# A change to a kernel

A Trainium2 kernel in Tile. Each change is traced through the code before it is run; then its result is given, and at the end why.

## The inputs

From the reference program:

~~~python
D_MODEL = 1024
BATCH = 1
SEQ = 1024
DEPTH = 1
ML_WIDTH = D_MODEL
ML_HEADS = 4
ML_HEAD_DIM = ML_WIDTH // ML_HEADS
ML_CHUNK = 128
CONV_WIDTH = 5
DA_WIDTH = D_MODEL
DA_HEADS = 8
DA_V_DIM = DA_WIDTH // DA_HEADS
DA_QK_DIM = DA_V_DIM // 2
Q_BLOCK = 128
ROPE_THETA = 10000.0
NORM_EPS = 1e-6
SEG_SIZES = (ML_WIDTH,) * 5 + (4 * ML_HEADS,) + (DA_WIDTH,) * 4 + (D_MODEL,) * 2
PROJ_WIDTH = sum(SEG_SIZES)
kernel_name = "hybrid_mlstm_diffattn_gated_block"
_drawn_inputs = setup_inputs
def setup_inputs(seed: int = 0) -> dict:
    key = jax.random.key(seed)
    ks = jax.random.split(key, 14)
    f32 = jnp.float32
    x = jax.random.normal(ks[0], (BATCH, SEQ, D_MODEL), f32)
    positions = (jnp.arange(SEQ, dtype=jnp.int32)[None, :]
                 + jax.random.randint(ks[1], (BATCH, 1), 0, 1024, dtype=jnp.int32))
    norm_g = 1.0 + 0.02 * jax.random.normal(ks[2], (DEPTH, D_MODEL), f32)
    w_in = jax.random.normal(ks[3], (DEPTH, D_MODEL, PROJ_WIDTH), f32) * D_MODEL ** -0.5
    zeros_h = jnp.zeros((ML_HEADS,), f32)
    f_off = jnp.linspace(3.0, 6.0, ML_HEADS, dtype=f32)
    gate_offsets = jnp.stack([zeros_h, f_off, zeros_h, f_off])
    ml_gate_b = 0.1 * jax.random.normal(ks[4], (DEPTH, 4, ML_HEADS), f32) + gate_offsets[None]
    ml_conv_w = jax.random.normal(ks[5], (DEPTH, CONV_WIDTH, 2 * ML_WIDTH), f32) * CONV_WIDTH ** -0.5
    ml_norm_g = 1.0 + 0.02 * jax.random.normal(ks[6], (DEPTH, ML_HEADS, ML_HEAD_DIM), f32)
    da_lambda = 0.1 * jax.random.normal(ks[7], (DEPTH, 4, DA_QK_DIM), f32)
    da_subln_g = 1.0 + 0.02 * jax.random.normal(ks[8], (DEPTH, DA_V_DIM), f32)
    gate_b = 0.02 * jax.random.normal(ks[9], (DEPTH, 2, D_MODEL), f32)
    w_branch_a = jax.random.normal(ks[10], (DEPTH, ML_WIDTH, D_MODEL), f32) * ML_WIDTH ** -0.5
    w_branch_b = jax.random.normal(ks[11], (DEPTH, DA_WIDTH, D_MODEL), f32) * DA_WIDTH ** -0.5
    w_out = jax.random.normal(ks[12], (DEPTH, D_MODEL, D_MODEL), f32) * D_MODEL ** -0.5
    final_g = 1.0 + 0.02 * jax.random.normal(ks[13], (D_MODEL,), f32)
    return {"x": x, "positions": positions, "norm_g": norm_g, "w_in": w_in,
            "ml_gate_b": ml_gate_b, "ml_conv_w": ml_conv_w, "ml_norm_g": ml_norm_g,
            "da_lambda": da_lambda, "da_subln_g": da_subln_g, "gate_b": gate_b,
            "w_branch_a": w_branch_a, "w_branch_b": w_branch_b, "w_out": w_out,
            "final_g": final_g}
def setup_inputs(seed=0):
    import zlib
    import numpy as np
    out = dict(_drawn_inputs(seed))
    spreads = {}
    factors = {'norm_g': 4.497, 'ml_norm_g': 8.0, 'da_subln_g': 8.0, 'gate_b': 8.0, 'final_g': 2.741}
    for name, (base, spread) in spreads.items():
        noise = np.random.default_rng([zlib.crc32(name.encode()), seed]).standard_normal(out[name].shape)
        drawn = base * np.exp(spread * noise) if base else spread * noise
        out[name] = __import__('jax').numpy.asarray(drawn.astype(out[name].dtype))
    for name, factor in factors.items():
        out[name] = (out[name] * factor).astype(out[name].dtype)
    return out
~~~

## The kernel

This version passes the check below. Parts that the changes do not touch are left out, as marked.

~~~python
import numpy as np
import concourse.bass as bass
import concourse.tile as tile
from concourse import mybir
from concourse.masks import make_identity
F32 = mybir.dt.float32
F32R = mybir.dt.float32r
I32 = mybir.dt.int32
AF = mybir.ActivationFunctionType
ALU = mybir.AluOpType
AX = mybir.AxisListType
S = 1024
D = 1024
EPS = 1e-6
NH_A, DH = 4, 256
NH_B = 8
# ... lines 17 to 20 left out
OFF = dict(aq=0, ak=1024, av=2048, ao=3072, az=4096, ag=5120, bq=5136, bk=6160, bv=7184, bz=8208, ga=9232, gb=10256)
# ... lines 22 to 29 left out
FILL = (1, 0, 0, 0, 0, 0, 0, 3)
MM = 0.214
TP = 0.109
LAG = dict(Th=2.2, Sh=3.2, PVh=3.7, Mh=8.1, Fh=5.0, qk=14.0, T=6.8, PV=3.7, M=4.5, F=0.4, TTh=1.9, TT=3.2, POh=1.6,
           PO=1.7, Wh=0.3, W=2.0, STh=2.1, ST=4.9, th=1.8, t=4.1, aq=9.0, outh=6.6, out=14.0, G=18.9)
class Unit:
    __slots__ = ("cost", "fn", "keys", "tag", "hold", "name", "after", "lane")
    def __init__(self, cost, fn, keys=(), tag=None, hold=0.0, name=None, after=(), lane=0):
        self.cost, self.fn, self.keys = cost, fn, keys
        self.tag, self.hold, self.name, self.after, self.lane = tag, hold, name, after, lane
def wide(t):
    return t.rearrange("p k e -> p (k e)").rearrange("p (k e) -> p k e", e=256)
class Weaver:
    def __init__(self):
        self.now, self.free, self.ends, self.banks, self.out, self.coming = 0.0, {}, {}, {}, [], set()
    def ready(self, u):
        t = 0.0
        for n, d in u.after:
            t = max(t, self.ends.get(n, INF if n in self.coming else 0.0) + d)
        if u.tag:
            held = sorted(self.free.get(u.tag, []))
            n = self.banks.get(u.tag, 1)
            if len(held) >= n:
                t = max(t, held[-n])
        return t
    def put(self, u):
        self.now = max(self.now, self.ready(u)) + u.cost
        if u.tag:
            self.free[u.tag] = (self.free.get(u.tag, []) + [self.now + u.hold])[-8:]
        if u.name:
            self.ends[u.name] = self.now
        self.out.append(u)
    def add(self, *units):
        for u in units:
            self.put(u)
    def weave(self, *lists):
        lanes = {}
        for i, un in enumerate(lists):
            total, c = sum(u.cost for u in un) or 1.0, 0.0
            for u in un:
                lanes.setdefault((i, u.lane), []).append((c / total, u))
                c += u.cost
        self.coming = {u.name for un in lists for u in un if u.name}
        heads = list(lanes.values())
        while heads:
            best = min(heads, key=lambda l: (max(self.ready(l[0][1]), self.now), l[0][0]))
            u = best.pop(0)[1]
            self.put(u)
            self.coming.discard(u.name)
            heads = [l for l in heads if l]
class Block:
    def __init__(self, tc, A):
        self.tc, self.nc, self.A = tc, tc.nc, A
        nc = self.nc
# ... lines 84 to 90 stand in the diff
        self.gc = {}
    def mm(self, out, pairs):
        n = len(pairs)
        for i, (l, r) in enumerate(pairs):
            self.t.matmul(out, lhsT=l, rhs=r, start=(i == 0), stop=(i == n - 1))
    def tr(self, out, in_):
        k = in_.shape[0]
        self.t.transpose(out, in_, self.ident[0:k, 0:k])
    def rsqrt(self, pool, ssq, scale, bias, name, bufs=1):
        shp = list(ssq.shape)
        t = lambda n: pool.tile(shp, F32, name=f"{name}_{n}", tag=f"rsq{n}{shp[1]}", bufs=bufs)
        val, y, w = t("v"), t("y"), t("w")
        if isinstance(bias, float):
            self.v.tensor_scalar(out=val, in0=ssq, scalar1=scale, scalar2=bias, op0=ALU.mult, op1=ALU.add)
        else:
            self.v.scalar_tensor_tensor(out=val, in0=ssq, scalar=scale, in1=bias, op0=ALU.mult, op1=ALU.add)
        self.p.tensor_tensor(out=y, in0=val, in1=self.mhalf[:, 0:shp[1]], op=ALU.pow)
        self.v.tensor_tensor(out=w, in0=y, in1=y, op=ALU.mult)
        self.v.tensor_tensor(out=w, in0=w, in1=val, op=ALU.mult)
        self.v.tensor_scalar(out=w, in0=w, scalar1=-0.5, scalar2=1.5, op0=ALU.mult, op1=ALU.add)
        self.v.tensor_tensor(out=y, in0=y, in1=w, op=ALU.mult)
        return y
    def col_src(self, key):
        kind = key[0]
        if kind == "w_in":
            return self.A["w_in"][0][:, key[1]:key[1] + 128]
        return self.A[kind][0][:, key[1]:key[1] + 128]
    def load_raw(self, key):
        if key in self.raws:
            return self.raws[key]
        raw = self.wpool.tile([128, 8, 128], F32, name="raw", tag="raw")
        if key[0] == "ag":
            src = self.A["w_in"][0][:, OFF["ag"]:OFF["ag"] + 16]
            self.q.dma_start(out=raw[:, :, 0:16], in_=src.rearrange("(k p) e -> p k e", p=128))
        elif key[0] in ("av", "bv"):
            o = OFF[key[0]] + 256 * key[1]
            src = self.A["w_in"][0][512 * key[2]:512 * key[2] + 512, o:o + 256]
            self.q.dma_start(out=wide(raw), in_=src.rearrange("(k p) e -> p k e", p=128))
        else:
# ... lines 130 to 136 stand in the diff
        if key[0] == "sw":
            return self.load_form(key)
        wH = self.wpool.tile([128, 8, 128], F32R, name="wH", tag="wH")
        wL = self.wpool.tile([128, 8, 128], F32R, name="wL", tag="wL")
        wHf = wH.bitcast(F32)
        if key[0] == "rope":
            _, h, half = key
            for i, seg in enumerate(("bq", "bk")):
                raw = self.load_raw(("w_in", OFF[seg] + h * 128))
                src = raw.rearrange("p k (j t i) -> p k j t i", j=2, t=2)[:, :, :, half, :]
                c = slice(64 * i, 64 * i + 64)
                vw = lambda x: x[:, :, c].rearrange("p k (j i) -> p k j i", j=2)
                self.a.copy(vw(wH), src)
                self.p.tensor_tensor(out=vw(wL), in0=src, in1=vw(wHf), op=ALU.subtract)
        elif key[0] == "ag":
            raw = self.load_raw(key)[:, :, 0:16]
            self.p.memset(wHf[:, :, 16:32], 0.0)
            self.a.copy(wH[:, :, 0:16], raw)
            self.p.tensor_tensor(out=wH[:, :, 32:48], in0=raw, in1=wHf[:, :, 0:16], op=ALU.subtract)
            del self.raws[key]
        else:
            raw = self.load_raw(key)
            self.a.copy(wH, raw)
            if self.opening or self.ml:
                for k in range(8):
                    self.p.tensor_tensor(out=wL[:, k], in0=raw[:, k], in1=wHf[:, k], op=ALU.subtract)
            else:
# ... lines 164 to 169 stand in the diff
        self.praws[p] = raws = []
        for seg, i in self.pairs[p]:
            pool = self.wpool if p % 2 == 0 else self.s0
            t = pool.tile([128, 8, 128], F32, name="raw", tag="raw", **({} if p % 2 == 0 else dict(bufs=2)))
            o = OFF[seg] + 128 * i
            self.q.dma_start(out=t, in_=self.A["w_in"][0][:, o:o + 128].rearrange("(k p) e -> p k e", p=128))
            raws.append(t)
    def load_form(self, key):
        _, p, f = key
        a, g = self.a, self.p
        self.pair_raws(p)
        if f == 0:
            self.pair_raws(p + 1)
        r1, r2 = self.praws[p]
        tag = "wH" if (7 * p + f) % 2 == 0 else "wL"
        t = self.wpool.tile([128, 8, 128], F32R, name=tag, tag=tag)
        H, Lo = t[:, 0:4], t[:, 4:8]
        lo, hi = slice(0, 4), slice(4, 8)
        tmp = lambda n: self.s0.tile([128, 4, 128], F32, name=n, tag=n, bufs=1)
        sub = lambda out, x, y: g.tensor_tensor(out=out, in0=x, in1=y, op=ALU.subtract)
        if f == 0:
            src = r1[:, lo]
        elif f == 1:
            self.s1f, self.s2f = tmp("s1f"), tmp("s2f")
            g.tensor_tensor(out=self.s1f, in0=r2[:, lo], in1=r2[:, hi], op=ALU.add)
            sub(self.s2f, self.s1f, r1[:, lo])
            src = self.s2f
        elif f == 2:
            src = tmp("s3f")
            sub(src, r1[:, lo], r2[:, lo])
        elif f == 3:
            src = self.s1f
        elif f == 4:
            src = r1[:, hi]
        elif f == 5:
# ... lines 205 to 211 left out
        self.wt[key] = (H, Lo)
    def pair_units(self, p, sink):
        v, a = self.v, self.a
        B = lambda half, o: (self.hH[half][:, o:o + 4], self.hL[half][:, o:o + 4])
        T = lambda i: (self.TH[i], self.TL[i])
# ... lines 217 to 275 left out
    def conv_sink(self, seg, n):
        v, a, p, box = self.v, self.a, self.p, {}
        def sink(i, j, ps, rest):
# ... lines 279 to 284 left out
            got.append(j)
# ... lines 286 to 289 left out
            y = self.big("y")[:, 0:S]
            for half in range(2):
                o = half * 512
                at = lambda x: self.cd[x][2 * n + i][:, o:o + 512]
                acc = self.bank("T")
                th = self.s0.tile([128, 512], F32, name="tz", tag="tz", bufs=2)
                a.mul(acc, raw[:, o:o + 512], w(0))
                for x in range(1, 5):
                    v.scalar_tensor_tensor(out=acc, in0=raw[:, o + x:o + x + 512], scalar=w(x), in1=acc, op0=ALU.mult, op1=ALU.add)
                a.activation(out=th, in_=acc, func=AF.Tanh, scale=0.5)
                yh, H = y[:, o:o + 512], raw[:, o:o + 512]
                v.scalar_tensor_tensor(out=yh, in0=th, scalar=1.0, in1=acc, op0=ALU.add, op1=ALU.mult)
                if seg == "ak":
                    self.q.dma_start(out=at("ak"), in_=yh)
                a.copy(H.bitcast(F32R), yh)
                self.q.dma_start(out=at(seg + "H"), in_=H)
                lo = th if seg == "ak" else yh
                p.tensor_tensor(out=lo.bitcast(F32R), in0=yh, in1=H, op=ALU.subtract)
                self.q.dma_start(out=at(seg + "L"), in_=lo)
        return sink
    def run(self, units):
        order = []
        for u in units:
            for k in u.keys:
                if k not in order:
                    order.append(k)
        last = {}
        for i, u in enumerate(units):
            for k in u.keys:
                last[k] = i
        nxt = 0
        for i, u in enumerate(units):
            if u.keys:
                need = max(order.index(k) for k in u.keys) + 1
                room = lambda k: sum(1 if x[0] == "sw" else 2 for x in self.wt) + (1 if k[0] == "sw" else 2) <= 6
                ahead = lambda k: nxt < need or nxt <= need + (4 if k[0] == "sw" else 1) and room(k)
# ... lines 326 to 332 stand in the diff
                if last[k] == i:
                    del self.wt[k]
    PIECES = 8
    def proj(self, key, half, done, H=None, name=None):
        box = {}
        step = 24 // self.PIECES
        def piece(i):
            if i == 0:
                box["ps"] = self.psA.tile([128, 512], F32, name="pj", tag="pj", bufs=2)
            ps, (wH, wL) = box["ps"], self.wt[key]
            rows = H or (lambda k: (self.hH[half][:, k, :], self.hL[half][:, k, :]))
            for n in range(i * step, (i + 1) * step):
                k, m = self.terms.get((key, half, n // 3), n // 3), n % 3
                rH, rL = rows(k)
                l, r = ((wH, rH), (wH, rL), (wL, rH))[m]
                self.t.matmul(ps, lhsT=l[:, k, :], rhs=r, start=(n == 0), stop=(n == 23))
            if i == self.PIECES - 1:
                done(ps)
        un = [Unit(MM * step, lambda i=i: piece(i), (key,)) for i in range(self.PIECES)]
        un[-1].name = name
        return un
    def v_units(self, seg, n, done, after=(), order=(0, 1, 2, 3)):
        box = {}
        def piece(s2, g):
            if g == 0:
                box["ps"] = self.psA.tile([128, 2, 256], F32, name="pj", tag="pj", bufs=2)
            ps = box["ps"]
            i, kh, k0 = g // 4, (g // 2) % 2, 2 * (g % 2)
            wH, wL = (wide(x) for x in self.wt[(seg, n, kh)])
            s = 2 * s2 + i
            c = slice((s % 4) * 128, (s % 4) * 128 + 128)
            for k in range(k0, k0 + 2):
                hH, hL = (x[s // 4][:, 4 * kh + k, c] for x in (self.hH, self.hL))
                for m, (l, r) in enumerate(((hH, wH), (hL, wH), (hH, wL))):
                    self.t.matmul(ps[:, i, :], lhsT=l, rhs=r[:, k, :], start=(kh == 0 and k == 0 and m == 0),
                                  stop=(kh == 1 and k == 3 and m == 2))
            if g == 7:
                done(s2, ps)
        return [Unit(6 * TP, lambda s2=s2, g=g: piece(s2, g), ((seg, n, (g // 2) % 2),), after=after)
                for s2 in order for g in range(8)]
# ... lines 373 to 407 left out
    def load_x(self, pool, half):
        if half == 0:
            self.xs = []
        for i in range(4 * half, 4 * half + 4):
            t = pool.tile([128, D], F32, name=f"x{i}", tag=f"x{i}")
            self.q.dma_start(out=t, in_=self.A["x"][0][i * 128:(i + 1) * 128, :])
            self.xs.append(t)
# ... lines 415 to 495 left out
    def angles(self):
# ... lines 497 to 525 left out
        for src in (cs, sn):
            rep = self.big("rep")[:, 0:S].rearrange("p (k a b) -> p k a b", k=8, a=4)
            v.tensor_copy(rep, src.unsqueeze(2).broadcast_to([128, 8, 4, 32]))
            self.reps.append(rep)
    def tables(self, i, g):
        if g == 0:
            n = ("cosT", "sinT")[i]
            setattr(self, n, self.tab.tile([128, S], F32, name=n, tag=n))
# ... lines 534 to 538 left out
    def ml_gates(self):
# ... lines 540 to 649 left out
                    self.tr(ps[:, 64 * i:64 * i + 64], src[:, i * 128:(i + 1) * 128])
                dst = cp.tile([128, 4 * NC, NB, 2], F32, name="gc_" + nm)
                for i in range(NB):
                    v.tensor_copy(dst[:, :, i, :].rearrange("p r d -> p d r"),
                                  ps[:, 64 * i:64 * i + 64].rearrange("p (d r) -> p d r", d=2)[:, :, 0:4 * NC])
                self.gc[nm] = dst
            ps = self.bank("T")
            self.tr(ps[:, 0:64], X["dcb"])
            self.dec = cp.tile([128, 2, 32], F32, name="dec128")
            v.tensor_copy(self.dec.rearrange("p d r -> p (d r)"), ps[:, 0:64])
        mm = [Unit(8 * MM, lambda h=h, i=i: products(h, i), (("ag",),)) for h in range(2) for i in range(2)]
        mm[-1].name = "gates"
        return [Unit(0.0, load)], mm, [Unit(0.2, chain, name="chain", after=(("gates", 17.0),)),
                                       Unit(0.1, weights, name="weights", after=(("chain", 5.0),)),
                                       Unit(1.0, columns, after=(("weights", 5.0),))]
    def gate_units(self, seg, i):
        key = ("w_in", OFF[seg] + 128 * i)
        idx = (0 if seg == "ga" else 8) + i
        def done(half, ps):
            t = self.wpool.tile([128, 512], F32, name="gt", tag="gt")
            self.a.activation(out=t, in_=ps, func=AF.Tanh, scale=0.5, bias=self.gbh[:, idx:idx + 1])
            (self.a if self.opening else self.q).dma_start(out=self.tg[seg][i][:, half * 512:(half + 1) * 512], in_=t)
        return sum((self.proj(key, half, lambda ps, half=half: done(half, ps)) for half in range(2)), [])
    def da_proj(self, h, st):
        A, v, a, p, q = self.A, self.v, self.a, self.p, self.q
        w1 = self.w1
        fb = lambda x: x.bitcast(F32)
        kA, kB = ("rope", h, 0), ("rope", h, 1)
        def first(half, pa):
            c = slice(half * 512, (half + 1) * 512)
            m = [w1.tile([128, 512], F32, name=f"m{i}", tag=f"m{i}", bufs=1) for i in range(2)]
            st["m"] = m
            v.tensor_tensor(out=m[0], in0=pa, in1=self.cosT[:, c], op=ALU.mult)
            v.tensor_tensor(out=m[1], in0=pa, in1=self.sinT[:, c], op=ALU.mult)
        def second(half, pb):
# ... lines 685 to 693 stand in the diff
            v.tensor_tensor(out=fb(hl[:, 3]), in0=pb, in1=self.cosT[:, c], op=ALU.mult)
            p.tensor_tensor(out=m[0], in0=m[0], in1=fb(hl[:, 2]), op=ALU.subtract)
            p.tensor_tensor(out=m[1], in0=fb(hl[:, 3]), in1=m[1], op=ALU.add)
            for i in range(2):
                a.copy(hl[:, i, :], m[i])
                p.tensor_tensor(out=hl[:, 2 + i, :], in0=m[i], in1=fb(hl[:, i, :]), op=ALU.subtract)
# ... lines 700 to 709 stand in the diff
            a.activation(out=g, in_=ps, func=AF.Tanh, scale=0.5)
            v.scalar_tensor_tensor(out=g, in0=g, scalar=1.0, in1=ps, op0=ALU.add, op1=ALU.mult)
        qk = []
        for half in range(2):
            qk += self.proj(kA, half, lambda ps, half=half: first(half, ps))
# ... lines 715 to 721 stand in the diff
        def done(s2, ps):
            for i, st in enumerate(sts):
                if s2 == 0:
                    st["v"] = tuple(w1.tile([128, 8, 128], F32R, name=f"v{x}", tag=f"v{x}", bufs=3) for x in "HL")
                vH, vL = (x[:, 2 * s2:2 * s2 + 2, :] for x in st["v"])
                src = ps[:, :, 128 * i:128 * i + 128]
                a.copy(vH, src)
                v.tensor_tensor(out=vL, in0=src, in1=vH.bitcast(F32), op=ALU.subtract)
        return self.v_units("bv", n, done, ((("PV", 2 * n - 2, 3, 1), 0.0),))
    def da_parts(self, h, st):
        v, a, p, q, w1 = self.v, self.a, self.p, self.q, self.w1
        def scores(t, j):
            if t == 0 and j == 0:
                st["Z"] = w1.tile([128, 2, 8], F32, name="Z", tag="Z", bufs=2)
                st["ms"] = w1.tile([128, 8], F32, name="ms", tag="ms", bufs=2)
                st["att"] = w1.tile([128, S], F32, name="att", tag="att", bufs=1)
            qH, qL = st["q", t // 4]
            c = slice((t % 4) * 128, (t % 4) * 128 + 128)
            Z = st["Z"]
            ps = self.bank("S", (128, S))
            for x, first in ((qH, True), (qL, False)):
                for kh in range(2):
                    o = slice(kh * 512, (kh + 1) * 512)
                    self.t.matmul(ps[:, o], lhsT=x[:, j, c], rhs=st["k"][:, j, o], start=first, stop=not first)
            nm = w1.tile([128, 1], F32, name="nm", tag="nm", bufs=3)
            v.tensor_reduce(out=nm, in_=ps, axis=AX.X, op=ALU.max, negate=True)
            e = w1.tile([128, S], F32, name=f"e{j}", tag=f"e{j}", bufs=2 if j == 0 else 1)
            a.activation(out=e, in_=ps, func=AF.Exp, bias=nm[:, 0:1], accum_out=Z[:, j, t:t + 1])
            st["e", j] = e
            if j == 1:
                e0 = st["e", 0]
                r = w1.tile([128, 1], F32, name="r", tag="r", bufs=1)
                v.reciprocal(out=r, in_=Z[:, 1, t:t + 1])
                v.tensor_scalar(out=r, in0=r, scalar1=Z[:, 0, t:t + 1], scalar2=self.nlam[:, 0:1], op0=ALU.mult, op1=ALU.mult)
                v.scalar_tensor_tensor(out=e0, in0=e, scalar=r[:, 0:1], in1=e0, op0=ALU.mult, op1=ALU.add)
                st["p", t] = e0
        def transposes(t, g):
            pt = st["p", t]
            s = slice((t % 2) * 128, (t % 2) * 128 + 128)
            if t % 2 == 0:
                st["pT", t // 2, g] = (w1.tile([128, 4, 256], F32R, name="pH", tag="pH", bufs=2),
                                       w1.tile([128, 4, 256], F32R, name="pL", tag="pL", bufs=2))
# ... lines 764 to 781 left out
        def squares(t2):
# ... lines 783 to 790 left out
            if t2 == 3:
                zz = w1.tile([128, 8], F32, name="zz", tag="zz", bufs=1)
                Z0 = st["Z"][:, 0, :]
                v.scalar_tensor_tensor(out=zz, in0=Z0, scalar=EPS, in1=Z0, op0=ALU.mult, op1=ALU.mult)
                rs = self.rsqrt(w1, st["ms"], 1.0 / 128.0, zz, "rb")
# ... lines 796 to 800 left out
        def finish():
            rs = st["rs"]
            ps = self.bank("PV")
            self.tr(ps[0:8, 0:128], rs)
            rb = w1.tile([128, 512], F32, name="rb", tag="rb", bufs=1)
            rows = rb[0:8, 0:128]
            a.copy(rows, ps[0:8, 0:128])
            st["rsd"] = dr = self.dram.tile([8, 128], F32, name="rsd", tag="rsd", bufs=2)
            q.dma_start(out=dr, in_=rows)
            st["rb"] = rb
            spread(0)
        def spread(half):
            src = st["rsd"][4 * half:4 * half + 4].rearrange("(o t) c -> o (t c)", o=1).broadcast_to([128, 512])
            q.dma_start(out=st["rb"], in_=src)
        def scale(half):
            g = st["g", half]
            v.scalar_tensor_tensor(out=g, in0=g, scalar=self.subln, in1=st["rb"], op0=ALU.mult, op1=ALU.mult)
            q.dma_start(out=self.yb[h][:, half * 512:(half + 1) * 512], in_=g)
            if half == 0:
                st["rb"] = w1.tile([128, 512], F32, name="rb", tag="rb", bufs=1)
                spread(1)
        return dict(
            S=lambda t, j: Unit(4 * MM, lambda: scores(t, j), tag="S", hold=LAG["Sh"], name=("S", h, t, j), after=((("qk", h), LAG["qk"]),)),
            T=lambda t, g: Unit(4 * TP, lambda: transposes(t, g), tag="T", hold=LAG["Th"], name=("T", h, t, g),
                                after=((("S", h, t, 1), LAG["T"]),)),
            PV=lambda t2, g: Unit(12 * TP, lambda: pv(t2, g), tag="PV" if g == 0 else None, hold=LAG["PVh"], name=("PV", h, t2, g),
                                  after=((("T", h, 2 * t2 + 1, g), LAG["PV"]),)),
            M=lambda t2: Unit(2 * TP, lambda: squares(t2), tag="PV", hold=LAG["Mh"], name=("M", h, t2),
                              after=((("PV", h, t2, 1), LAG["M"]), (("z", h if t2 == 3 else -1), 0.0))),
            G=lambda half: Unit(0.0, lambda: scale(half), name=("G", h, half)),
            F=lambda: Unit(TP, finish, tag="PV", hold=LAG["Fh"], after=((("M", h, 3), LAG["F"]),)))
    @staticmethod
    def da_cycle(cur, prev, t):
        before = cur if t > 0 else prev
        un = []
        if cur:
            un.append(cur["S"](t, 0))
# ... lines 838 to 845 stand in the diff
            un += [own["PV"](pair, 0), own["PV"](pair, 1)]
        if before:
            un.append(before["T"]((t - 1) % 8, 0))
        if cur:
            un.append(cur["S"](t, 1))
        if prev and t == 3:
            un.append(prev["F"]())
        if before:
            un.append(before["T"]((t - 1) % 8, 1))
        return un
    def ml_head(self, n, st):
        v, a, p, q, w2 = self.v, self.a, self.p, self.q, self.w2
        gc = self.gc
        row = lambda c: n * NC + c
        loc = {}
        low = lambda out, x, hi: v.tensor_tensor(out=out, in0=x, in1=hi.bitcast(F32), op=ALU.subtract)
        def load_k(c):
            x = loc["ak", c] = w2.tile([128, 2, L], F32, name="akf", tag=f"kf{c}", bufs=1)
            for i in range(2):
                q.dma_start(out=x[:, i], in_=self.cd["ak"][2 * n + i][:, c * L:(c + 1) * L])
        def load_parts(seg, c):
            st[seg, c] = tuple(w2.tile([128, 2, L], F32R, name=seg + y, tag=f"{seg}{y}{c}", bufs=1) for y in "HL")
            for x, y in zip(st[seg, c], "HL"):
                for i in range(2):
                    q.dma_start(out=x[:, i].bitcast(F32), in_=self.cd[seg + y][2 * n + i][:, c * L:(c + 1) * L])
        def load_gb(c):
            for d in range(2):
                t = loc["gb", d, c] = w2.tile([128, L], F32, name="gb", tag=f"gb{d}{c}", bufs=1)
                q.dma_start(out=t, in_=self.gg[d, row(c):row(c) + 1, :].broadcast_to([128, L]))
        def vv(c, ps):
            k = c if n % 2 == 0 else (2, 1, 0, 4)[c]
            H, Lo = st["v", c] = tuple(w2.tile([128, NB, DH + 2], F32R, name=f"v{y}", tag=f"v{y}{k}", bufs=1) for y in "HL")
            p.memset(H[:, :, DH:DH + 2].bitcast(F32), 1.0)
            p.memset(Lo[:, :, DH:DH + 2].bitcast(F32), 0.0)
            a.copy(H[:, :, 0:DH], ps)
            low(Lo[:, :, 0:DH], ps, H[:, :, 0:DH])
# ... lines 882 to 902 left out
        def state(c, d, i):
# ... lines 904 to 906 left out
            prev = loc.get(("C", d, c))
            if i == 0:
                loc["C", d, to] = prev if d == 0 and prev is not None else \
                    w2.tile([128, 2, DH + 2], F32, name=f"C{d}", tag=f"C{d}", bufs=1 if d == 0 else 3)
            C = loc["C", d, to]
# ... lines 912 to 917 left out
            if prev is None:
                v.tensor_copy(C[:, i, :], ps[:, 0:DH + 2])
            else:
                v.scalar_tensor_tensor(out=C[:, i, :], in0=prev[:, i, :], scalar=self.dec[:, d, row(c):row(c) + 1],
                                       in1=ps[:, 0:DH + 2], op0=ALU.mult, op1=ALU.add)
        def split(c):
            for d in range(2):
                if (d, c) in ((0, 0), (1, NC - 1)):
                    continue
                C = loc["C", d, c]
# ... lines 928 to 932 left out
        def scores(tt):
            c, b = tt // NB, tt % NB
            ts = slice(b * 128, b * 128 + 128)
            (qH, qL), (kH, kL) = st["aq", c], st["ak", c]
            S_ps = self.bank("SS")
            pairs = []
            for i in range(2):
                pairs += [(qH[:, i, ts], kH[:, i, :]), (qH[:, i, ts], kL[:, i, :]), (qL[:, i, ts], kH[:, i, :])]
# ... lines 941 to 943 left out
            for d in range(2):
# ... lines 945 to 952 left out
                Ws.append(W)
            loc["S", tt] = (Ws, den)
        def t_tile(tt):
# ... lines 956 to 959 left out
            st["h"].append(w2.tile([128, DH], F32, name="hm", tag="hm", bufs=12))
            ts = slice(b * 128, b * 128 + 128)
            qH, qL = st["aq", c]
            dirs = [d for d in range(2) if (c > 0 if d == 0 else c < NC - 1)]
            inter = self.bank("I", (128, 2, 512))
            for d in dirs:
                CH, CL = loc["CS", d]
                pairs = []
                for i in range(2):
                    pairs += [(qH[:, i, ts], CH[:, i, :]), (qH[:, i, ts], CL[:, i, :]), (qL[:, i, ts], CH[:, i, :])]
# ... lines 970 to 1034 left out
        do = lambda f, *x: Unit(0.0, lambda: f(*x))
        step = lambda f: lambda *x: [do(f, *x)]
        return dict(k=step(load_k), HL=lambda c: [do(load_parts, seg, c) for seg in ("ak", "aq")], gb=step(load_gb),
                    v=self.v_units("av", n, vv, order=(3, 2, 1, 0)), weigh=step(weigh),
                    state=lambda c, d: [do(state, c, d, i) for i in range(2)], split=step(split), S=step(scores),
                    I=step(t_tile), T=step(transposes), P=step(pv), scale=step(scale), g=step(load_g),
                    O=lambda half: [do(out, i, half) for i in range(2)])
    def ml_units(self, heads, gates):
        x, un = heads[0], []
# ... lines 1044 to 1054 left out
        prev = None
        for n, x in enumerate(heads):
# ... lines 1057 to 1061 left out
            for t in range(8):
                y, u = (x, t - 1) if t else (prev, 7)
# ... lines 1064 to 1074 left out
                if prev and t in (1, 2):
                    un += prev["scale"](4 * t - 4)
                if y:
                    un += y["P"](u)
                if prev and t in (2, 3):
                    un += prev["O"](t - 2)[0:1]
# ... lines 1081 to 1088 left out
                if prev and t in (1, 2):
                    un += prev["scale"](4 * t - 2)
                m = share[t][1] // 2
                fill(m)
                if prev and t in (2, 3):
                    un += prev["O"](t - 2)[1:2]
                fill(share[t][1] - m)
                if prev and t in (0, 2):
                    un += prev["g"](t // 2)
# ... lines 1098 to 1100 left out
            prev = x
        m = len(other) // 2
        un += prev["T"](7) + other[:m] + prev["g"](0) + prev["P"](7) + other[m:] + prev["scale"](0) + prev["scale"](2)
        return un, prev["O"](0) + prev["g"](1) + prev["scale"](4) + prev["scale"](6) + prev["O"](1)
# ... lines 1105 to 1112 left out
        pool, bufs = {"yb": (self.wy, 16), "mb": (self.wy, 8), "r": (self.wr, 16)}[which]
        return pool.tile([128, S], dt, name="sl_" + which, tag=which, bufs=bufs)
    def mix_units(self, seg, st):
# ... lines 1116 to 1137 left out
        un = []
        for i in range(8):
            un.append(Unit(0.0, lambda i=i: start(i)))
# ... lines 1141 to 1204 left out
        un = [Unit(0.0, begin), Unit(0.0, lambda: load(0))]
# ... lines 1206 to 1209 left out
    def build(self):
        tc = self.tc
        opened = {}
        def enter(name, attr, **k):
            def f():
                cm = tc.tile_pool(name=name, bufs=1, reuse_waits="tile", **k)
                setattr(self, "_" + attr, cm.__enter__())
                setattr(self, attr, _Late(self, "_" + attr))
                opened[name] = cm
            setattr(self, attr, _Late(self, "_" + attr))
            return Unit(0.0, f)
        def banks(name, **b):
            e = enter(name, "psB", space=bass.MemoryType.PSUM)
            return Unit(0.0, lambda: (setattr(self, "banks", b), e.fn()))
        def leave(*names):
            return Unit(0.0, lambda: [opened.pop(name).__exit__(None, None, None) for name in names])
        do = lambda f, cost=0.0: Unit(cost, f)
        pool = lambda *x, **k: tc.tile_pool(*x, **k)
        with pool(name="const", bufs=1) as self.const, \
# ... lines 1229 to 1232 left out
            def keep(*engines):
                def f():
                    if kept:
                        kept.pop().__exit__(None, None, None)
                    if engines:
                        kept.append(tc.manual_schedule(engines=set(engines)))
# ... lines 1239 to 1246 left out
            for n in range(NH_A):
                for i, seg in enumerate(("ak", "aq")):
                    self.pairs.append(((seg, 2 * n), (seg, 2 * n + 1)))
                    sinks.append(self.conv_sink(seg, n))
                    self.pairs.append((("ao", 2 * n + i), ("az", 2 * n + i)))
                    sinks.append(self.oz_sink(2 * n + i))
# ... lines 1253 to 1257 left out
            fill = lambda m: sum((self.gate_units(*gq.pop(0)) for _ in range(m)), [])
            def begin():
# ... lines 1260 to 1264 left out
                self.load_small(self.p0)
                self.load_raw(keys[0])
                self.load_x(self.p0, 1)
                self.load_raw(keys[1])
                self.load_rest(self.p0)
                self.norm_gain()
            sts = [dict() for _ in range(NH_B)]
            stm = [dict() for _ in range(NH_A)]
            st3 = {}
            w = Weaver()
            w.add(enter("h", "hpool"), enter("tab", "tab", side="right"), enter("tf", "tf", side="right"),
                  enter("p0", "p0", side="right"), banks("ps0", T=6), keep(E.PE, E.Activation, E.DVE, E.Pool), do(begin))
            k = self.PIECES
            g0, g1, g2, g3 = (fill(1) for _ in range(4))
            for i, n in enumerate((0, 4, 1, 5, 2, 6, 3, 7)):
                self.terms[g0[0].keys[0], 1, i] = n
            keys = [g[0].keys[0] for g in (g0, g1, g2, g3)]
            each = lambda f: (lambda *x: do(lambda: [f(*((y,) if isinstance(y, int) else y)) for y in x]))
            nA, nB, nC, tb, tx, ld = (each(f) for f in (self.norm_a, self.norm_b, self.norm_c, self.transpose_block,
                                                        self.transpose_x, lambda i: self.load_w(keys[i])))
            sA, sB, sL = each(self.sums_a), each(self.sums_b), each(self.sums_l)
            sp, fp = each(lambda i: self.split_h(0, i, self.xps[i])), each(lambda j: self.first_part(self.p0, j))
            w.add(nA(0), nB(0), nC(0), tb(0), nA(1), nB(1), nA(2), nC(1), tb(1), nB(2), nA(3), nC(2), tb(2), nB(3), nC(3), tb(3))
            w.add(ld(0), sp(0), fp(0), *[sp(i) for i in range(1, 8)], fp(1), nA(4), ld(1), nA(5), *g0[:k])
            w.add(nB(4), nC(4), nA(6), nB(5), nC(5), nA(7), ld(2), fp(2, 3, 4, 5, 6, 7), nB(6), nC(6), nB(7), nC(7), *g1[:k])
            w.add(*g2[:4], tx(0, 4, 1, 5), *g2[4:6], sA(0), tx(2, 6), *g2[6:k])
            w.add(*g0[k:k + 4], tx(3, 7), sB((0, 1)), *g0[k + 4:k + 7], sB((0, 0)), sA(1), sL((0, 2), (0, 3)), g0[k + 7])
            w.add(sB((1, 1), (1, 0)), sA(2), sL((1, 2), (1, 3)), ld(3), *g1[k:], sB((2, 1), (2, 0)), sA(3), sL((2, 2), (2, 3)))
            w.add(*g2[k:], sB((3, 1), (3, 0)), sL((3, 2), (3, 3)), do(lambda: (self.params(), self.lam(self.p0))), keep(E.PE))
            w.add(do(lambda: setattr(self, "opening", False)), leave("p0"), enter("s0", "s0", side="right"), *g3)
            gl, gmm, (chain, weights, columns) = self.ml_gates()
            tab = [do(lambda i=i, g=g: self.tables(i, g), 4 * TP) for i in range(2) for g in range(2)]
            more = {1: gl + gmm, 4: [chain], 5: [weights], 6: [columns], 7: [do(self.angle_loads)], 8: [do(self.angles)],
                    10: tab[0:2], 11: tab[2:4]}
            for i in range(len(self.pairs)):
                w.add(*more.get(i, []), *self.pair_units(i, sinks[i]))
# ... lines 1301 to 1308 stand in the diff
                main = sum((self.da_cycle(cur, prev, t) for t in range(8)), [])
                ahead = qk[h + 1] if h + 1 < NH_B else []
                if h + 1 == NH_B:
                    nxt = fill(FILL[h]) + z[h]
                elif h % 2 == 1:
                    nxt = ahead + self.da_v((h + 1) // 2, sts[h + 1:h + 3]) + fill(FILL[h])
                else:
# ... lines 1316 to 1322 stand in the diff
            w.add(leave("ps1", "w1", "tab"))
            w.add(enter("w2", "w2", side="right"), banks("ps2", T=2, SS=1, PO=1, I=1))
            ml, late = self.ml_units([self.ml_head(n, stm[n]) for n in range(NH_A)], fill(2))
            w.add(do(lambda: setattr(self, "ml", True)), *ml)
            rest = fill(len(gq))
            cut = len(rest) // 4
            w.add(*rest[:5])
            w.weave(late, rest[5:cut])
            w.add(do(lambda: setattr(self, "ml", False)), leave("ps2", "w2"), enter("wy", "wy", side="right"))
            yb = lambda x: self.slot("yb")
            loads = [do(lambda k=k: st3.__setitem__(("gb", k), self.load_y(self.yb, k, yb)), 1.0) for k in range(8)]
            w.weave(loads, rest[cut:])
            w.add(leave("h"), enter("wr", "wr"))
            passB = self.mix_units("gb", st3)
            r = lambda x: self.slot("r")
            loads = [do(lambda k=k: st3.__setitem__(("ga", k), self.load_y(self.ya, k, r)), 1.0) for k in range(4)]
            w.add(*passB[:len(passB) // 2])
            w.weave(loads, passB[len(passB) // 2:])
            w.add(*[do(lambda k=k: st3.__setitem__(("ga", k), self.load_y(self.ya, k, yb))) for k in range(4, 8)])
            passA = self.mix_units("ga", st3)
            loads = [do(lambda k=k: self.load_wo(k, st3, "yb"), 1.0) for k in range(3)]
            k = len(passA) // 2
            w.add(*passA[:k])
            w.weave(loads, passA[k:2 * k - 2 * self.PIECES])
            w.add(*[do(lambda k=k: self.load_wo(k, st3, "w")) for k in (3, 4)])
            w.add(*passA[2 * k - 2 * self.PIECES:])
            w.add(*[do(lambda k=k: self.load_wo(k, st3, "r")) for k in (5, 6, 7)])
            w.add(*self.out_units(st3))
            w.add(leave("wr"), leave("wy"), keep())
            units = w.out
            self.run(units)
class _Pool:
    def __init__(self, pool, bufs):
        self.pool, self.bufs = pool, bufs
    def tile(self, shape, dt, name=None, tag=None):
        return self.pool.tile(shape, dt, name=name, tag=tag, bufs=self.bufs[tag])
# ... lines 1359 to 1361 left out
    def tile(self, *x, **k):
        return getattr(self.owner, self.attr).tile(*x, **k)
_INS = ["x", "positions", "norm_g", "w_in", "ml_gate_b", "ml_conv_w", "ml_norm_g", "da_lambda", "da_subln_g", "gate_b",
# ... lines 1365 to 1370 left out
    def add(name, a):
        arrays[f"in_{name}_dram"] = a
        args[name] = nc.dram_tensor(f"in_{name}_dram", a.shape, mybir.dt.from_np(a.dtype), kind="ExternalInput").ap()
# ... lines 1374 to 1381 left out
~~~

## The check

Each version is built for the chip and then run in the instruction-level simulator with its race detector on. The run must end, and the outputs must be finite and agree with the reference within bounds. A version can fail by a data race, a semaphore race, a deadlock, NaN or inf, wrong values, a read of memory that it has not written, or a refusal by the build. The simulator fills memory that was never written with NaN and refuses most reads of bytes that still belong to an earlier tile. Tile gives a tile its slot at its first write; tiles of one tag take their slots in the order in which the code first writes them, while other ready work may be reordered; a deadlock over slots is found when the kernel is built.

## Change 1, to the kernel above

~~~diff
--- before.py
+++ after.py
@@ -84,7 +84,7 @@
         self.v, self.a, self.p, self.t, self.q = nc.vector, nc.scalar, nc.gpsimd, nc.tensor, nc.sync
         self.wt = {}
         self.raws = {}
-        self.ml, self.opening, self.terms = False, True, {}
+        self.ml, self.opening, self.ahead, self.terms = False, True, False, {}
         self.rs, self.tk, self.loaded = {}, {}, set()
         for n in ("w1", "w2", "wy", "wr"):
             setattr(self, n, _Late(self, "_" + n))
@@ -130,7 +130,7 @@
             self.q.dma_start(out=raw, in_=self.col_src(key).rearrange("(k p) e -> p k e", p=128))
         self.raws[key] = raw
         return raw
-    def load_w(self, key):
+    def load_w(self, key, nxt=None):
         if key in self.wt:
             return
         self.loaded.add(key)
@@ -164,6 +164,8 @@
                 self.p.tensor_tensor(out=wL, in0=raw, in1=wHf, op=ALU.subtract)
             del self.raws[key]
         self.wt[key] = (wH, wL)
+        if nxt and self.ahead:
+            self.load_raw(("w_in", OFF["bq"] + nxt[1] * 128) if nxt[0] == "rope" else nxt)
     def pair_raws(self, p):
         if p >= len(self.pairs) or p in self.praws:
             return
@@ -326,7 +328,7 @@
                 while nxt < len(order) and (order[nxt] in self.loaded or not self.opening
                                             and (order[nxt][0] != "sw" or hasattr(self, "_s0")) and ahead(order[nxt])):
                     if order[nxt] not in self.loaded:
-                        self.load_w(order[nxt])
+                        self.load_w(order[nxt], order[nxt + 1] if nxt + 1 < len(order) else None)
                     nxt += 1
             u.fn()
             for k in u.keys:
@@ -685,9 +687,8 @@
             c = slice(half * 512, (half + 1) * 512)
             if half == 0:
                 st["k"] = w1.tile([128, 2, S], F32R, name="kst", tag="kst", bufs=2)
-            qH = w1.tile([128, 2, 512], F32R, name="qH", tag="qH", bufs=3)
-            qL = w1.tile([128, 2, 512], F32R, name="qL", tag="qL", bufs=3)
-            st["q", half] = (qH, qL)
+            qq = w1.tile([128, 4, 512], F32R, name="qq", tag="qq", bufs=3)
+            st["q", half] = (qq[:, 0::2], qq[:, 1::2])
             m = st["m"]
             hl = w1.tile([128, 4, 512], F32R, name="hl", tag="hl", bufs=1)
             v.tensor_tensor(out=fb(hl[:, 2]), in0=pb, in1=self.sinT[:, c], op=ALU.mult)
@@ -700,10 +701,9 @@
             dr = self.dram.tile([4, 4, 32, 512], F32, name="stk", tag="stk", bufs=2)
             for g in range(4):
                 q.dma_start(out=dr[g].rearrange("c i s -> i c s"), in_=fb(hl[32 * g:32 * g + 32]))
+            for o in range(2):
+                q.dma_start(out=fb(qq[64 * o:64 * o + 64]), in_=dr[0:2].rearrange("j (p c) i s -> (c i) (j p) s", p=2))
             q.dma_start(out=fb(st["k"][:, :, c]), in_=dr[2:4].rearrange("j c i s -> (c i) j s"))
-            for o in range(2):
-                for x, y in ((qH, 0), (qL, 2)):
-                    q.dma_start(out=fb(x[64 * o:64 * o + 64]), in_=dr[0:2, y:y + 2].rearrange("j c i s -> (c i) j s"))
         kz = ("w_in", OFF["bz"] + 128 * h)
         def zz(half, ps):
             st["g", half] = g = w1.tile([128, 512], F32, name="zg", tag="zg", bufs=2)
@@ -715,7 +715,7 @@
             qk += self.proj(kB, half, lambda ps, half=half: second(half, ps), name=("qk", h))
         z = self.proj(kz, 0, lambda ps: zz(0, ps)) + self.proj(kz, 1, lambda ps: zz(1, ps), name=("z", h))
         for half in range(2):
-            z[(half + 1) * self.PIECES - 1].after = ((("G", h - 1, half), LAG["G"]),)
+            z[(half + 1) * self.PIECES - 1].after = ((("G", h - 1, half), LAG["G"] / (half + 1)),)
         return qk, z
     def da_v(self, n, sts):
         a, v, w1 = self.a, self.v, self.w1
@@ -838,8 +838,8 @@
         own = cur if t >= 4 else prev
         if own and t % 2 == 0:
             un.append(own["M"]((t // 2 - 2) % 4))
-        if prev and t in (4, 5):
-            un.append(prev["G"](t - 4))
+        if prev and t in (4, 6):
+            un.append(prev["G"](t // 2 - 2))
         own = cur if t >= 3 else prev
         pair = ((t - 1) // 2 - 1) % 4
         if own and t % 2 == 1:
@@ -1301,8 +1301,7 @@
             w.add(leave("ps0", "s0", "tf"), enter("w1", "w1", side="right"), banks("ps1", S=2, T=1, PV=1))
             w.banks.update(S=2)
             qk, z = zip(*[self.da_proj(h, sts[h]) for h in range(NH_B)])
-            c = len(qk[0]) // 2
-            w.add(*qk[0][:c], *z[0], *qk[0][c:], *self.da_v(0, sts[0:2]))
+            w.add(do(lambda: setattr(self, "ahead", True)), *qk[0], *z[0], *self.da_v(0, sts[0:2]))
             prev = None
             for h in range(NH_B):
                 cur = self.da_parts(h, sts[h])
@@ -1316,7 +1315,7 @@
                     nxt = z[h - 1] + ahead + fill(FILL[h]) + z[h] if h else ahead + fill(FILL[0])
                 w.weave(main, nxt)
                 prev = cur
-            end = sum((self.da_cycle(None, prev, t) for t in range(6)), [])
+            end = sum((self.da_cycle(None, prev, t) for t in range(7)), [])
             w.weave(end[:-3], fill(2))
             more, c = fill(1), self.PIECES // 2
             w.add(*more[:c], end[-3], *more[c:2 * c], end[-2], *more[2 * c:3 * c], end[-1], *more[3 * c:])
~~~

### Trace

1. The diff, hunk by hunk.
 - `__init__`: adds the flag `self.ahead`, False.
 - `load_w`: takes `nxt`. Once the flag is set it calls `load_raw` for the next key (`wpool` tag `raw`, sync queue).
 - `run`: passes `order[nxt + 1]` or None.
 - `second`: tags `qH`, `qL` (3 bufs each) become one `qq` [128,4,512] with 3 bufs. Views are `0::2` and `1::2`. Four q loads become two, placed before the k load.
 - `z`: the lag of half 1 becomes `LAG["G"]/2`.
 - `da_cycle`: `G` goes to t = 4 and 6.
 - Head 0: `qk[0]` is no longer split around `z[0]`, and the flag is set there.
 - `end`: `range(7)`.

2. Does `qq` hold the right planes? `dr[g]` receives `hl[32g:32g+32]`, so `dr[j, c, i, s]` has c = 0,1 for the high parts and c = 2,3 for the low parts. Segment q is g = 0,1. The old load used `dr[0:2, y:y+2]`, so row 32c+i of plane j held `dr[j, y+c, i]`. The new pattern splits c_full = 2p+c. Plane 2j+p, row 32c+i, holds `dr[j, 2p+c, i]`. Plane 0 is (j0, high), 1 is (j0, low), 2 is (j1, high), 3 is (j1, low). `0::2` gives planes 0,2 and `1::2` gives planes 1,3, so `x[:, j, c]` in `scores` reads the same numbers. Both o = 0 and o = 1 write 64 rows, covering 128.

3. Can the view be formed? DRAM steps in elements: j 65536, p 32768, c 16384, i 512. (c i): 16384 = 32·512. (j p): 65536 = 2·32768. Both merge into single steps, giving [64, 4, 512] with a contiguous last dim, against the destination [64, 4, 512]. On the SBUF side partitions come from dim 0 only, as the Trainium skill's SBUF page requires. The strided view `0::2` then `[:, j, c]` is a contiguous run for `matmul`, starting at partition 0.

4. Space and slots: the old cost was 3·4096 + 3·4096 = 24576 bytes per partition. The new one is 3·8192 = 24576, the same. Three slots hold (h,0), (h,1), (h+1,0). Then (h+1,1) needs (h,0), last read by S(3,1) of head h. Could its loads block the sync queue with that reader behind them? In an odd cycle the side list is qk 20.5 plus bv 20.9, so the last qk unit starts near fraction 0.48. The main list costs about 32.1 and S(3,1) starts near 14.7, fraction 0.46. The reader is nominally earlier, and `G` costs 0, so this fraction does not move. Even reversed, S(3,1) needs only q and k of head h, which were loaded before. The release set of one `qq` is the union of the old pair's, and both halves of that pair were read by the same S units.

5. The k load is now after the q loads. It reads `dr[2:4]`, written by stores g = 2,3, and Tile records those dependencies. `stk` has 2 bufs. The DMA page of the Trainium skill says queue order does not order dependent DMAs; here completion waits from tracked accesses do, and none is removed.

6. Prefetch: which bytes, and under which key? Where a cycle has rope keys, rope(h,0) is followed by rope(h,1), and that by bz, bv or gate. After the load before rope(h,0), `load_raw(("w_in", OFF["bq"]+128h))` writes one raw. `load_w` for rope(h,0) finds it under that same key and loads bk. Next is rope(h,1), whose bq key is cached, so nothing is loaded. After rope(h,1), whose reads are already traced, the next key's raw is loaded. For `bv`, `av`, `w_in` and the branch keys, `load_raw(nxt)` uses exactly the key that the later `load_w` looks up and deletes.

7. Can the raw slots cycle? At least two slots exist, since rope needs both bq and bk. With exactly two: prefetched bq, then bk, then the next raw takes a slot freed by rope(h,1), traced before it. Each raw waits only on earlier traced readers. Those readers wait on `wH`/`wL` slots as before, because the `room` test and the moment of `load_w` are unchanged. Could a prefetch hit an `sw` key or one already loaded? The `sw` keys are all used before the flag is set, and the keys loaded in the opening come earlier in `order`. The last key passes None. No orphan raw arises.

8. Head 0: the old order had kA, kB and bz live at once. Now kA and kB finish their two halves before bz, so no more weights are live. `m` and `hl` with 1 buf are written and read in the order kA then kB for each half, as `proj` appends them.

9. `G` at t = 6: `F` at t = 3 makes `rb` and spreads half 0. G0 at t = 4 reads it, makes the next `rb`, and spreads half 1. G1 at t = 6 reads that. The next `F` is at t = 3 of the following cycle, so the one-buf `rb` order holds. t//2−2 gives 0 and 1.

10. `zg` has 2 bufs. z[2] ends the side list of cycle 2, with half 1 waiting for ("G",1,1), now at t = 6 of that same main list. Does the main list wait for z[2]? M(3) of head 1 needs z[1], first in the side list. z[2] is needed only by M(3) in cycle 3. While G is in `coming` the Weaver yields INF, so the main list goes first. Cycle 7 with z[7] and G(6,1) behaves alike. The divided lag changes modelled time, by which the Weaver picks the next unit; the name still forces that `z` unit behind its `G` in the trace order.

11. The tail: with cur None the units are M2, T, T at t=0; PV, PV at t=1; M3; F; G0 at t=4; nothing at 5; G1 at 6. `range(7)` therefore includes G(7,1), and `end[-3:]` is still F, G0, G1, all before `leave("ps1","w1","tab")`.

12. Left out: the `wpool` buffer counts and `load_wo`. Neither printed line contradicts the above. The riskiest new access is the merged q load with its interleaved planes, closed by `"j (p c) i s -> (c i) (j p) s"` against `(qq[:, 0::2], qq[:, 1::2])`. The next is the raw prefetch, closed by the identical key in `load_raw`. No fault has been found, so the version is expected to pass; a residual risk is a slot order shifted by the new weave.

Verdict before the run: it passes the check (chance of passing: 85 in 100).

### Result

The version passed the check. It also gave the right result on a Trainium2 chip.

## Why change 1 passed

A near version produced NaN or inf:

~~~text
NonfiniteError: yb7_97 has 65536 nan elements, 50%
~~~

From that version to this one:

~~~diff
--- before.py
+++ after.py
@@ -1316,5 +1316,5 @@
                 w.weave(main, nxt)
                 prev = cur
-            end = sum((self.da_cycle(None, prev, t) for t in range(6)), [])
+            end = sum((self.da_cycle(None, prev, t) for t in range(7)), [])
             w.weave(end[:-3], fill(2))
             more, c = fill(1), self.PIECES // 2
~~~

The easiest break is the tail of the attention branch. `da_cycle` now emits `prev["G"](t // 2 - 2)` for `t in (4, 6)`, so half 1 of a head is scaled and stored at t = 6. For heads 0 to 6 the following head's cycle runs `for t in range(8)` and reaches t = 6. Head 7 has only `self.da_cycle(None, prev, t)`, so the bound of that loop decides.

With `range(7)` the last three units are F, G(7,0) and G(7,1). The slices `end[:-3]`, `end[-3]`, `end[-2]` and `end[-1]` issue all of them before `leave("ps1", "w1", "tab")`.

With `range(6)`, t stops at 5 and G(7,1) is never created. The printed store in `scale`, `q.dma_start(out=self.yb[h][:, half * 512:(half + 1) * 512], in_=g)`, then never runs for h = 7, half = 1. That leaves 128 × 512 = 65536 of 128 × 1024 elements unwritten, 50%, which matches `yb7_97 has 65536 nan elements, 50%`. The NaN is the simulator's fill. No wait fails; the writer is simply absent.

The deciding rule comes from the code: every half of `yb` needs its `G` unit. The fill of unwritten memory is the check's rule, and the message confirms it.

The trace in hindsight. The forecast was right. Step 11 decided it: for head 7 it lists G0 at t = 4, nothing at t = 5 and G1 at t = 6, and finds that `range(7)` includes G(7,1). The recount agrees, and the last three units are F, G0, G1 as stated. Step 12 ranks the merged q load and the prefetch as the riskiest accesses; the near run shows that the tail bound, which step 11 had closed, was the live one. Step 7 infers at least two raw slots, since the `wpool` counts are left out. The pass in the simulator and on the chip settles that slot doubt, the plane order of `qq` and the prefetch keys for this version.

To carry over. When a unit is moved to a later step of a shared cycle function, check every caller's loop bound, the drain after the last head above all, and confirm that each output slice still has its writer and that slices such as `end[-3:]` still pick the intended units.
